# A change to a kernel

A Trainium2 kernel in Tile. Each change is traced through the code before it is run; then its result is given, and at the end why.

## The inputs

From the reference program:

~~~python
D_MODEL = 1024
BATCH = 1
SEQ = 1024
DEPTH = 1
GM_WIDTH = D_MODEL
GM_GROUPS = 8
GM_GROUP_DIM = GM_WIDTH // GM_GROUPS
GM_CHUNK = 128
SSM_D_INNER = 2 * D_MODEL
SSM_HEAD_DIM = 64
SSM_HEADS = SSM_D_INNER // SSM_HEAD_DIM
SSM_GROUPS = 8
SSM_HEADS_PER_GROUP = SSM_HEADS // SSM_GROUPS
SSM_STATE = 128
SSM_CONV = 4
SSM_CHUNK = 128
SSM_CONV_DIM = SSM_D_INNER + 2 * SSM_GROUPS * SSM_STATE
N_BRANCH = 2
SPLITS = (
    GM_WIDTH,
    2 * GM_WIDTH,
    3 * GM_WIDTH,
    3 * GM_WIDTH + SSM_D_INNER,
    3 * GM_WIDTH + SSM_D_INNER + SSM_CONV_DIM,
    3 * GM_WIDTH + SSM_D_INNER + SSM_CONV_DIM + SSM_HEADS,
    3 * GM_WIDTH + SSM_D_INNER + SSM_CONV_DIM + SSM_HEADS + D_MODEL,
)
N_IN = 3 * GM_WIDTH + SSM_D_INNER + SSM_CONV_DIM + SSM_HEADS + N_BRANCH * D_MODEL
EPS = 1e-6
kernel_name = "hybrid_gmlp_ssd_gated_merge"
_drawn_inputs = setup_inputs
def setup_inputs(seed: int = 0) -> dict:
    key = jax.random.key(seed)
    ks = jax.random.split(key, 24)
    nrm = jax.random.normal
    L, D = DEPTH, D_MODEL
    dt0 = jnp.exp(jax.random.uniform(ks[10], (L, SSM_HEADS), minval=np.log(1e-3), maxval=np.log(1e-1)))
    return {
        "x": nrm(ks[0], (BATCH, SEQ, D), jnp.float32),
        "c": nrm(ks[1], (BATCH, D), jnp.float32),
        "ada_w": nrm(ks[2], (L, D, 3 * D), jnp.float32) * D ** -0.5,
        "ada_b": 0.01 * nrm(ks[3], (L, 3 * D), jnp.float32),
        "norm_w": 1.0 + 0.1 * nrm(ks[4], (L, D), jnp.float32),
        "w_in": nrm(ks[5], (L, D, N_IN), jnp.float32) * D ** -0.5,
        "gm_ln_w": 1.0 + 0.1 * nrm(ks[6], (L, GM_WIDTH), jnp.float32),
        "gm_ln_b": 0.01 * nrm(ks[7], (L, GM_WIDTH), jnp.float32),
        "gm_ws": nrm(ks[8], (L, GM_GROUPS, GM_CHUNK, GM_CHUNK), jnp.float32) * GM_CHUNK ** -0.5,
        "gm_bs": 1.0 + 0.1 * nrm(ks[9], (L, GM_GROUPS, GM_CHUNK), jnp.float32),
        "conv_w": nrm(ks[11], (L, SSM_CONV, SSM_CONV_DIM), jnp.float32) * SSM_CONV ** -0.5,
        "conv_b": 0.01 * nrm(ks[12], (L, SSM_CONV_DIM), jnp.float32),
        "dt_bias": dt0 + jnp.log(-jnp.expm1(-dt0)),
        "a_log": jnp.log(jax.random.uniform(ks[13], (L, SSM_HEADS), minval=1.0, maxval=16.0)),
        "d_skip": 1.0 + 0.1 * nrm(ks[14], (L, SSM_HEADS), jnp.float32),
        "ssm_norm_w": 1.0 + 0.1 * nrm(ks[15], (L, SSM_D_INNER), jnp.float32),
        "w_proj_a": nrm(ks[16], (L, GM_WIDTH, D), jnp.float32) * GM_WIDTH ** -0.5,
        "w_proj_b": nrm(ks[17], (L, SSM_D_INNER, D), jnp.float32) * SSM_D_INNER ** -0.5,
        "w_out": nrm(ks[18], (L, D, D), jnp.float32) * D ** -0.5,
        "final_norm_w": 1.0 + 0.1 * nrm(ks[19], (D,), jnp.float32),
    }
def setup_inputs(seed=0):
    import zlib
    import numpy as np
    out = dict(_drawn_inputs(seed))
    spreads = {}
    factors = {'ada_b': 5.493,
     'gm_ln_w': 3.422,
     'gm_ln_b': 39.527,
     'conv_b': 24.003,
     'd_skip': 20.294,
     'gm_bs': 2.72}
    for name, (base, spread) in spreads.items():
        noise = np.random.default_rng([zlib.crc32(name.encode()), seed]).standard_normal(out[name].shape)
        drawn = base * np.exp(spread * noise) if base else spread * noise
        out[name] = __import__('jax').numpy.asarray(drawn.astype(out[name].dtype))
    for name, factor in factors.items():
        out[name] = (out[name] * factor).astype(out[name].dtype)
    return out
~~~

## The kernel

This version passes the check below. Parts that the changes do not touch are left out, as marked.

~~~python
from contextlib import ExitStack
import concourse.bass as bass
import concourse.tile as tile
from concourse import mybir
from concourse._compat import with_exitstack
from concourse.masks import make_identity
F32 = mybir.dt.float32
F32R = mybir.dt.float32r
I32 = mybir.dt.int32
AF = mybir.ActivationFunctionType
ALU = mybir.AluOpType
PSUM = bass.MemoryType.PSUM
# ... lines 13 to 15 left out
S = 1024
KT = D // P
NCH = S // P
NG = 8
HPG = 4
NH = 32
# ... lines 22 to 35 left out
):
# ... lines 37 to 48 left out
    v_d = dt_([NG, P, NCH * P], "v_d")
# ... lines 50 to 64 left out
    def mm(acc, l, r, first=True, last=True):
        pin(PE.matmul(acc, l, r, start=first, stop=last))
# ... lines 67 to 81 left out
    nhalf = cst([P, NCH], "nhalf")
    V.memset(nhalf, -0.5)
    def rsqrt(dst, v, tmp):
        V.tensor_scalar(dst.bitcast(I32), v.bitcast(I32), -0.5, float(0x5F3759DF),
                        op0=ALU.mult, op1=ALU.add)
        for _ in range(3):
            V.tensor_mul(tmp, dst, dst)
            V.scalar_tensor_tensor(tmp, tmp, -0.5, v, op0=ALU.mult, op1=ALU.mult)
            V.scalar_tensor_tensor(dst, tmp, 1.5, dst, op0=ALU.add, op1=ALU.mult)
# ... lines 91 to 98 left out
    dthq = cst([P, NCH * NH], "dthq")
    dde = cst([P, NCH * NH], "dde")
    nacs = cst([P, NCH * NH], "nacs")
    cd = cst([P, NCH * NH], "cd")
    ssq = cst([P, NG * NCH + 24], "ssq")
# ... lines 104 to 108 left out
    hpool = tc.tile_pool(name="hpool", bufs=1, reuse_waits="tile")
# ... lines 110 to 112 left out
    for nm in BN:
# ... lines 114 to 131 left out
    w4 = [w4p, 6]
    def wide(name, dt=F32):
        return w4[0].tile([P, S], dt, name=name, tag="w4", bufs=w4[1])
    with tc.tile_pool(name="p0", bufs=1, reuse_waits="tile") as p0:
# ... lines 136 to 140 left out
        xt = [p0.tile([P, D], F32, name=f"x{t}", tag=f"x{t}") for t in range(NCH)]
# ... lines 142 to 156 left out
        at = 0
# ... lines 158 to 184 left out
        load_x(range(4, NCH))
# ... lines 186 to 190 left out
        def warm(n):
            for _ in range(n):
# ... lines 193 to 198 left out
        pin(V.scalar_tensor_tensor(sc, sc, 1.0, par[:, 0:8], op0=ALU.add, op1=ALU.mult))
# ... lines 200 to 214 left out
        def modulation(n):
# ... lines 216 to 218 left out
            pin(V.scalar_tensor_tensor(md[:, 1:2], pm[:, 257:258], par[:, 24 + k : 25 + k], par[:, 8 + k : 9 + k],
                                       op0=ALU.add, op1=ALU.mult))
            mds[n] = md
        def transposes(n, h):
            k = KS[n]
            px = pxs[n, h] if n + h == 0 else ax(f"px{n}_{h}", "px")
# ... lines 225 to 227 left out
        def rows_of_h(n, h):
# ... lines 229 to 241 left out
            else:
                pin(V.tensor_scalar(hf, px, md[:, 1:2], md[:, 0:1], op0=ALU.mult, op1=ALU.add))
# ... lines 244 to 270 left out
        sq0 = p0.tile([P, NCH], F32, name="sq0", tag="sq0")
        rs = p0.tile([P, NCH], F32, name="rs", tag="rs")
# ... lines 273 to 275 left out
        def factors(a, b):
            bs = slice(a, b)
            pin(V.tensor_scalar(sq0[:, bs], sq0[:, bs], 1.0 / D, EPS, op0=ALU.mult, op1=ALU.add))
# ... lines 279 to 285 left out
        def squares(a, b):
# ... lines 287 to 289 left out
        squares(0, 3)
        squares(3, 4)
# ... lines 292 to 305 left out
        squares(4, 7)
        for t in (4, 5):
            normed(t, 0, V)
        squares(7, 8)
# ... lines 310 to 313 left out
        for _ in range(6):
# ... lines 315 to 323 left out
        for _ in range(2):
# ... lines 325 to 330 left out
        for _ in start:
            pass
        def prepare(n):
            a, b = halves(n)
            k = (n - 2) // 2
            def second():
                modulation_product(n)
                transposes(n, b)
                if n % 2 == 0:
                    dt_products(k)
                modulation(n)
                if n % 2:
                    t_sum(k, 3)
                rows_of_h(n, a)
                if n % 2 == 0:
                    t_sum(k, 0)
                rows_of_h(n, b)
                if n % 2:
                    t_part(k, "t3")
                    t_part(k, "t2")
                else:
                    t_sum(k, 1)
            if n == 2:
                return {
                    4: lambda: (transposes(1, 1), rows_of_h(1, 1), matvec(n)),
                    8: lambda: (transposes(n, a), second()),
                }
            return {2: lambda: (matvec(n), transposes(n, a)), 7: second}
# ... lines 359 to 368 left out
        for n in range(1, KT):
            todo = prepare(n + 1) if n + 1 < KT else {}
            for at, _ in enumerate(first_products(n), 1):
# ... lines 372 to 387 left out
    def first_gate(i):
# ... lines 389 to 391 left out
        later(2 + i, store, th_d[i * P : (i + 1) * P, :], sg)
    def small_parameters():
# ... lines 394 to 398 left out
        at = 0
# ... lines 400 to 403 left out
        later(4, small_parameters2, pkb)
    def small_parameters2(pkb):
        pp = bank("pp1")
# ... lines 407 to 413 left out
    def first_dt():
        dtt = wide("dtt")[:, 0:512]
        pin(V.tensor_copy(dtt, pd))
        later(2, store, dt_d, dtt)
    def bank(name):
        if pairs_done:
            pairs_done.append(name)
            if len(pairs_done) % 4 == 2:
                return psum.tile([P, 512], F32, name=name, tag="px", bufs=2)
        return psum.tile([P, 512], F32, name=name, tag="bk", bufs=6)
    tasks = []
    slot = [0]
    def later(delay, f, *a):
        tasks.append((slot[0] + delay, f, a))
    def run_tasks():
        slot[0] += 1
        due = [t for t in tasks if t[0] <= slot[0]]
        for t in due:
            tasks.remove(t)
            t[1](*t[2])
    def wt(name, tag, bufs, dt=F32R):
# ... lines 435 to 437 left out
        for nm, col, k0 in (("11", c1, 0), ("21", c2, 0), ("22", c2, 4), ("12", c1, 4)):
# ... lines 439 to 458 left out
    def product(ps, l, bn, first=True):
        (lh, ll), (rh, rl) = l, bop[bn]
# ... lines 461 to 464 left out
        run_tasks()
    pending, pairs_done = [], []
    def pair(name, ops, done1, done2, after=None, whole=False):
        keep = pin if name in first_c1 and not p2r else lambda i: i
        after = after or (lambda n: None)
        def out(f, *a):
            with tc.high_priority():
                keep(f(*a))
        def p2():
            pz = bank(f"z{name}")
# ... lines 475 to 478 left out
        c1 = first_c1.pop(name) if name in first_c1 else wide(f"c1{name}")
        out(A.copy, c1[:, 0:512], px)
        after(0)
        py = bank(f"y{name}")
# ... lines 483 to 487 left out
        if pending:
            pending.pop()()
# ... lines 490 to 516 left out
        else:
            pending.append(p4)
# ... lines 519 to 521 left out
    bst = gx.tile([P, NCH, 2, 6], F32, name="bst", tag="bst")
    mv = gx.tile([P, NCH, 2], F32, name="mv", tag="mv")
    vr = gx.tile([P, 3, NCH], F32, name="vr", tag="vr")
    def dt_part1():
# ... lines 526 to 529 left out
        later(2, dt_part1a, dtt, sm1, sm2)
    def dt_part1a(dtt, sm1, sm2):
        v3 = lambda t: t.rearrange("p (a b) -> p a b", a=NCH)
        bc = lambda t: t.unsqueeze(1).to_broadcast([P, NCH, NH])
        n = NCH * NH
        e, q, pl, dtr = (sm1[:, i] for i in range(4))
        dth, adt = sm2[:, 0], sm2[:, 1]
        pt = bank("pdtt")
# ... lines 538 to 543 left out
        V.tensor_tensor(v3(dtr), v3(pt[:, 0:n]), bc(dtb), op=ALU.add)
        V.scalar_tensor_tensor(e, dtr, -1.0, dtr, op0=ALU.mult, op1=ALU.max)
        A.activation(e, e, AF.Exp, scale=-1.0)
        later(2, dt_part1b, e, q, pl, dtr, dth, adt)
    def dt_part1b(e, q, pl, dtr, dth, adt):
# ... lines 549 to 553 left out
        later(2, dt_part1c, e, q, pl, dtr, dth, adt, (17, 15, 13, 11))
    def dt_part1c(e, q, pl, dtr, dth, adt, ms):
        for m in ms:
            V.scalar_tensor_tensor(pl, pl, 1.0 / m, q, op0=ALU.add, op1=ALU.mult)
        if ms[-1] == 11:
            later(2, dt_part1c, e, q, pl, dtr, dth, adt, (9, 7, 5, 3))
        else:
            later(2, dt_part1d, e, pl, dtr, dth, adt)
    def dt_part1d(e, pl, dtr, dth, adt):
        v3 = lambda t: t.rearrange("p (a b) -> p a b", a=NCH)
        bc = lambda t: t.unsqueeze(1).to_broadcast([P, NCH, NH])
        V.scalar_tensor_tensor(pl, pl, 1.0, e, op0=ALU.add, op1=ALU.mult)
        V.tensor_scalar(dtr, dtr, 0.0, 0.5, op0=ALU.max, op1=ALU.mult)
# ... lines 567 to 570 left out
        V.tensor_scalar_mul(dthq, dth, 2.0)
        later(8, dt_part2, dth, adt)
    def dt_part2(dth, adt):
        n = NCH * NH
        pa = bank("pacs")
# ... lines 576 to 579 left out
        V.tensor_add(dde, pa[:, n : 2 * n], nacs)
        A.activation(dde, dde, AF.Exp)
        V.tensor_mul(dde, dde, dthq)
        later(3, dt_part3)
    def dt_part3():
        act = wide("act")[0:NH, :]
        for q in range(2):
            pt = bank(f"pact{q}")
# ... lines 588 to 594 left out
    def mix_weights():
# ... lines 596 to 600 left out
        later(4, mix_weights2, wsn)
    def mix_weights2(wsn):
        nonlocal wst
        wst = gx.tile([P, NG, P], F32, name="wst", tag="wst")
        for q in range(2):
            pw = bank(f"pw{q}")
# ... lines 607 to 609 left out
        later(3, mix_weights3)
    def mix_weights3():
        for q in range(2):
            pr = bank(f"prs{q}")
            mm(pr, ones, wst[:, q * 4 : q * 4 + 4, :].rearrange("p a b -> p (a b)"))
            for i in range(4):
                g = q * 4 + i
                gs = slice(g * P, (g + 1) * P)
                V.scalar_tensor_tensor(bsb[:, gs], pr[:, i * P : (i + 1) * P], lnb[:, g : g + 1], bsb[:, gs],
                                       op0=ALU.mult, op1=ALU.add)
    gacc = [None]
    def gate_part(ks):
        if gacc[0] is None:
            gacc[0] = wide("gacc")
        for k in ks:
# ... lines 625 to 628 left out
            else:
                V.scalar_tensor_tensor(gacc[0], w, sc[:, k : k + 1], gacc[0], op0=ALU.mult, op1=ALU.add)
        if ks[-1] == KT - 1:
            gb = gm.tile([P, D], F32, name="gb", tag="bsb")
            load(gb, ada_b[:, 2048:3072].to_broadcast([P, D]))
            later(7, gate_part2, gb)
    def gate_part2(gb):
        for n in range(2):
            pg = bank(f"pg{n}")
# ... lines 638 to 641 left out
        for i in range(8):
            later(10 + 11 * i + 33 * (i > 5), gated_weights, gb, i)
    WO = {"b11": 0, "b21": 1, "b22": 2, "t3": 3, "t1": 4, "t4": 5, "t2": 6}
    def gated_weights(gb, i):
# ... lines 646 to 651 left out
        later(2, gated_products, i, r4, gb)
    def gated_products(i, r4, gb):
# ... lines 654 to 657 left out
        later(1, gated_parts, i, r4)
    def gated_parts(i, r4):
        gated_store(i, r4[:, 1:4], 0, 3)
        later(2, gated_sums, i, r4)
    def gated_sums(i, r4):
        for d, a, b in ((1, 0, 1), (0, 3, 0), (3, 3, 1), (2, 2, 3)):
            V.tensor_sub(r4[:, d], r4[:, a], r4[:, b])
        later(1, gated_store, i, r4, 3, 7)
# ... lines 666 to 671 left out
    def wb_load(i):
        k, j = halves_b[i]
        wbr[i] = raw = pre.tile([P, 4, 2 * P], F32, name=f"wbr{i}", tag="wbr")
        for k0, t in ((k, raw[:, 0:4:3]), (k + KT, raw[:, 1:3])):
            load(t, w_proj_b[k0 * P : (k0 + 1) * P, :].rearrange("p (b j c) -> p j b c", b=2, j=2)[:, j])
    def wb_parts(i, name, at, n, t):
        hl = pre.tile([P, n, 2, 2 * P], F32R, name=f"{name}{at}_{i}", tag=name)
        A.copy(hl[:, :, 0], t)
        later(1, wb_low, i, hl, at, n, t)
# ... lines 681 to 684 left out
    def wb_quarter(i):
        wb_parts(i, "wba", 4, 1, wbr[i][:, 2:3])
        later(1, wb_sums, i)
    def wb_sums(i):
        raw = wbr.pop(i)
# ... lines 690 to 695 left out
        later(2, wb_parts, i, "wbb", 2, 2, raw[:, 0:2])
    def v_block():
        V_OPS = (("p1", "b11", "x"), ("p5", "t1", "y"), ("p6", "t2", "x"), ("p3", "b22", "y"), ("p7", "t3", "x"),
                 ("p2", "b21", "y"), ("p4", "t4", "x"))
        units = [(nm, k) for nm, _, _ in V_OPS for k in range(4)]
        kept, wops, pair_of = {}, {}, {}
        early = 6
        def quadrant(nm, k):
            r, c = {"11": (0, 0), "21": (0, 1), "22": (4, 1), "12": (4, 0)}[nm]
            w = wt(f"av{nm}_{k}", "ws", 8, F32)
# ... lines 706 to 712 left out
        def operands(u):
            nm, k = units[u]
            q = pair_of.pop(u)
# ... lines 716 to 723 left out
            elif nm == "p3":
                t = kept.pop(k)
# ... lines 726 to 734 left out
        live, loaded = [0], [0]
        def ahead():
            while loaded[0] < len(units) and live[0] + (2 if units[loaded[0]][0] in ("p5", "p7") else 1) <= 8:
# ... lines 738 to 748 left out
        ps["x"] += [bank(f"vx{j}") for j in (2, 3)]
# ... lines 750 to 762 left out
        def emptied(nm):
            with tc.high_priority():
# ... lines 765 to 774 left out
            if nm in ("p3", "p7", "p2", "p4"):
                for i in range(2):
                    later(1 + i, finished, to, i)
        for u, (nm, k) in enumerate(units):
            _, bn, pn = V_OPS[u // 4]
            if u == 4:
                ps["y"] = [bank(f"vy{j}") for j in range(4)]
# ... lines 782 to 787 left out
            for i, n, j in at:
                (bh, bl), (wh, wl) = (bop[bn][v][units[i][1]] for v in range(2)), wops[i]
# ... lines 790 to 792 left out
            if u:
                wops.pop(u)
# ... lines 795 to 802 left out
            if k == 3:
                emptied(nm)
                if nm == "p3":
                    ps["y"] = [bank(f"vz{j}") for j in range(4)]
            run_tasks()
    def v_stats():
        for ch in range(NCH):
# ... lines 810 to 812 left out
        V.scalar_tensor_tensor(vr[:, 2, :], mv[:, :, 0], -1.0, vr[:, 1, :], op0=ALU.mult, op1=ALU.mult)
    vns = {}
    def mix_load(g):
        vns[g] = vn = wide(f"vm{g}")
        load(vn, v_d[g])
        for ch in range(NCH):
            cs = slice(ch * P, (ch + 1) * P)
            A.activation(vn[:, cs], vn[:, cs], AF.Identity, scale=vr[:, 1, ch : ch + 1], bias=vr[:, 2, ch : ch + 1])
    def mix(g):
        vn = vns.pop(g)
        ya = wide(f"ya{g}")
        gs = slice(g * P, (g + 1) * P)
        for q in range(2):
            pm = bank(f"mix{g}_{q}")
# ... lines 827 to 829 left out
            V.scalar_tensor_tensor(
                ya[:, q * 512 : (q + 1) * 512].rearrange("p (a b) -> p a b", a=4),
                pm.rearrange("p (a b) -> p a b", a=4), lnw[:, g : g + 1],
                bsb[:, gs].unsqueeze(1).to_broadcast([P, 4, P]), op0=ALU.mult, op1=ALU.add)
# ... lines 834 to 845 left out
    def conv_done(i, g, r):
        def done(cc):
            ac = wide(f"ac{i}")
            A.activation(ac, cc, AF.Identity, scale=conv_wt[:, 3, i : i + 1], bias=conv_bt[:, i : i + 1])
            for s in (1, 2, 3):
                V.scalar_tensor_tensor(ac[:, s:], cc[:, : S - s], conv_wt[:, 3 - s, i : i + 1], ac[:, s:],
                                       op0=ALU.mult, op1=ALU.add)
# ... lines 853 to 863 left out
            store(th_d[i * P : (i + 1) * P, :], cg)
        return done
    def gcol(i):
        return (COL_GA if i < 8 else COL_GB) + (i % 8) * P
    jobs = []
    convs = []
    for g in range(NG):
        convs.append((f"cb{g}", COL_XBC + (24 + g) * P, COL_XBC + (16 + g) * P,
                      conv_done(24 + g, g, 0), conv_done(16 + g, g, 1), None))
        convs.append((f"x{g}", COL_XBC + 2 * g * P, COL_XBC + (2 * g + 1) * P,
                      conv_done(2 * g, g, 2), conv_done(2 * g + 1, g, 3), None))
    light = []
    for g in range(NG):
        light.append((f"z{g}", COL_Z + 2 * g * P, COL_Z + (2 * g + 1) * P, z_done(g, 0), z_done(g, 1), None))
    gpairs = []
    for i in range(2, 16, 2):
        gpairs.append((f"g{i}", gcol(i), gcol(i + 1), gate_done(i), gate_done(i + 1), None))
    for g in range(NG):
        jobs.append(convs.pop(0))
        jobs.append((f"uz{g}", COL_ZG + g * P, COL_U + g * P, zg_done(g), u_done(g), g))
    light = [p for q in zip(light, gpairs[:5] + [None] * 3) for p in q if p]
    while convs:
        jobs.append(convs.pop(0))
        for _ in range(1 if len(convs) in (1, 4, 7) else 2):
            jobs.append(light.pop(0))
    tail = gpairs[5:]
    def fac(t, g, s):
# ... lines 891 to 897 stand in the diff
                i = f()
        else:
            i = f()
        last[key] = i.ins
        return i
    def beside_step():
        for w in work:
            if w[0] <= slot[0]:
                work.remove(w)
                w[1](*w[2:])
                return
    class Group:
        def __init__(self, g):
            self.g, self.pre, self.st, self.yz, self.y = g, {}, None, {}, {}
        def fetch(self, s):
            g, nm = self.g, f"{self.g}_{s}"
            n = nstep[0] % NSET
            nstep[0] += 1
            pool, b = (p2r, 2) if n < 2 else (p2q, NSET - 2)
            dcy = pool.tile([P, HPG, 2, P], F32, name=f"dcy{nm}", tag="dcy", bufs=b)
            load(dcy.rearrange("p h i l -> p (h i l)"),
                 acs_d[g, s].rearrange("h t -> (h t)").unsqueeze(0).to_broadcast([P, HPG * 256]))
            sl = pool.tile([P, 6, 256], F32, name=f"sl{nm}", tag="sl", bufs=b)
            load(sl, s_d[g][:, s])
            if n < 2:
                ea = p2r.tile([P, 2, 256], F32, name=f"ea{nm}", tag="ea", bufs=2)
            else:
                ea = turn(ea_r, f"ea{nm}", F32).rearrange("p (j t) -> p j t", j=2)
            self.pre[s] = (sl, dcy, ea)
        def mask(self, s):
            sl, dcy, ea = self.pre[s]
            for hh in range(2):
                link("A", lambda: A.activation(ea[hh * HD : (hh + 1) * HD],
                                               dcy.rearrange("p (j e) i l -> p e j (i l)", e=2)[hh * HD : (hh + 1) * HD, hh],
                                               AF.Exp))
            d8 = dcy.rearrange("p h i l -> p (h i) l")
            link("G", lambda: G.affine_select(out=d8, in_=d8, compare_op=ALU.is_ge, fill=-1e30, base=0,
                                pattern=[[0, 2 * HPG], [1, P]], channel_multiplier=-1))
        def decay(self, s):
            dcy, sub = self.pre[s][1], fac(nacs, self.g, s)
            for i in range(2):
                for h in range(HPG):
                    link("A", lambda: A.activation(dcy[:, h, i, :], dcy[:, h, i, :], AF.Exp,
                                                   bias=sub[:, i, h : h + 1]))
        def prep(self, s):
            g, nm = self.g, f"{self.g}_{s}"
            sl, dcy, ea = self.pre[s]
            px, pc = bank(f"px{nm}"), bank(f"pc{nm}")
            for i in range(2):
                tsl = slice(i * P, (i + 1) * P)
                mm(pc[:, i * P : (i + 1) * P], sl[:, 1, tsl], sl[:, 0, tsl])
                tp(pc[:, 256 + i * P : 256 + (i + 1) * P], sl[:, 1, tsl], ident)
# ... lines 950 to 990 stand in the diff
            if self.st is not None:
# ... lines 992 to 998 stand in the diff
            else:
                link("V", lambda: V.tensor_add(self.next, self.next, sp[:, i * 256 : (i + 1) * 256]))
            self.st = self.next
            self.sts.append(self.st)
        def back(self, s):
            sl = self.pre[s][0]
            yn = bank(f"yn{self.g}_{s}")
            for i in range(2):
                if self.sts[i] is not None:
                    for j in range(2):
                        mm(yn[:, j * 256 + i * P : j * 256 + (i + 1) * P], self.sts[i][:, j * P : (j + 1) * P],
                           sl[:, 0, i * P : (i + 1) * P])
            self.evacuate(s, self.y.pop(s), yn)
            if s % 2:
                self.post(s // 2)
        def evacuate(self, s, y1, yn):
            g, nm = self.g, f"{self.g}_{s}"
            sl, ea = self.pre[s][0], self.pre[s][5]
            if s % 2 == 0:
                self.yz[s // 2] = p2r.tile([P, 2, 512], F32, name=f"yz{nm}", tag="w4", bufs=4)
            yz = self.yz[s // 2][:, :, (s % 2) * 256 : (s % 2 + 1) * 256]
            m = turn(ym_r, f"ym{nm}", F32).rearrange("p (j t) -> p j t", j=2)
            t0 = 0 if s else P
            link("V", lambda: V.tensor_tensor(m[:, :, t0:], yn.rearrange("p (j l) -> p j l", j=2)[:, :, t0:], ea[:, :, t0:],
                                op=ALU.mult))
            link("G", lambda: G.tensor_add(y1[:, :, t0:], y1[:, :, t0:], m[:, :, t0:]))
            link("G", lambda: G.tensor_mul(yz, y1, sl[:, 4:6]))
        def post(self, q):
            g = self.g
            for j in range(2):
                store(yb_d[2 * g + j][:, q * 512 : (q + 1) * 512], self.yz[q][:, j])
            yz = self.yz[q]
            if g < NG - 2 or q == 0:
                later(8, self.squares, q, [yz[:, j] for j in range(2)])
            else:
                self.late = [yz[:, j] for j in range(2)]
                later(5, self.late_squares)
        def late_squares(self):
            sq = self.late
            for j in range(2):
                pin(A.activation(sq[j], sq[j], AF.Square))
            G.tensor_add(sq[0], sq[0], sq[1])
        def squares(self, q, sq):
            for j in range(2):
                link("A", lambda: A.activation(sq[j], sq[j], AF.Square))
# ... lines 1044 to 1050 stand in the diff
            pq, row = rows_bank[0](f"pq{g}_{q}"), (cwt, tri)[g % 2]
            for i in range(4):
                mm(pq[32 * i : 32 * i + 32, 0:P], ones[:, 0:32], sq[0][:, i * P : (i + 1) * P])
            keep = pin if late else lambda i: i
            with tc.high_priority():
                keep(V.tensor_scalar(row, pq[:, 0:P], 1.0 / 256, EPS, op0=ALU.mult, op1=ALU.add))
            keep(nc.scalar.dma_start(ms_d[g][:, q * 512 : (q + 1) * 512].rearrange("o (i p) -> (o i) p", p=P),
                                     row[0:P:32, :]))
            if q == 1 and not late:
                later(3, self.post3)
        def columns(self):
            return ssq[:, self.g * NCH : (self.g + 1) * NCH]
        def post3(self):
            load(self.columns(), ms_d[self.g].rearrange("o (p c) -> (o p) c", p=P))
            if self.g < NG - 2:
                work.append((slot[0] + 3, self.root))
        def root(self):
            f = lambda: G.tensor_tensor(self.columns(), self.columns(), nhalf, op=ALU.pow)
            if self.g < NG - 2:
                link("G", f)
                later(3, self.post4)
            else:
                f()
        def post4(self):
            store(rs_d[self.g].rearrange("o (p c) -> (o p) c", p=P), self.columns())
    groups = [Group(g) for g in range(NG)]
    rows_bank = [bank]
    order = [(2 * r + j, s) for r in range(NG // 2) for s in range(4) for j in range(2)]
    done_f, done_m, done_d = [0], [0], [0]
    def fetch(n):
        while done_f[0] < min(n, len(order)):
            g, s = order[done_f[0]]
            groups[g].fetch(s)
            done_f[0] += 1
    def masks(n):
        while done_m[0] < min(n, len(order)):
            g, s = order[done_m[0]]
            groups[g].mask(s)
            done_m[0] += 1
    def decays(n):
        while done_d[0] < min(n, len(order)):
# ... lines 1092 to 1104 stand in the diff
    later(216, dt_part1)
    later(25, small_parameters)
    later(30, mix_weights)
    for i in range(4):
        later(78 + (138 - 78) // 3 * i, gate_part, [2 * i, 2 * i + 1])
    yas, was, war, ya_raw, ya_tags = [], {}, {}, {}, {}
    room = [f"{nm}{v}{k}" for nm in BN for v in "hl" for k in range(4)]
    def take(name, tag=None, dt=F32R):
        return hp.tile([P, 512], dt, name=name, tag=tag or room.pop(0))
    def ring(n):
        return [room.pop(0) for _ in range(n)], [0]
    def turn(r, name, dt=F32R):
        tags, at = r
        at[0] += 1
        return take(name, tags[(at[0] - 1) % len(tags)], dt)
    def ya_load(k):
        ya_tags[k] = tags = [room.pop(0) for _ in range(4)]
        yh, yl = ([take(f"y{v}{k}{i}", tags[2 * n + i]) for i in range(2)] for n, v in enumerate("hl"))
        for i in range(2):
            load(f32(yl[i]), ya_d[k][:, i * 512 : (i + 1) * 512])
        ya_raw[k] = yh, yl
    def ya_operand(k):
        yh, yl = ya_raw[k]
        for i in range(2):
            pin(A.copy(yh[i], f32(yl[i])))
            pin(V.tensor_sub(yl[i], f32(yl[i]), f32(yh[i])))
        yas.append((yh, yl))
    war_r, wah_r, wal_r = [], [], []
    def wa_load(dd):
        war[dd] = []
        for i in range(2):
            wr = turn(war_r[0], f"wa{dd}_{i}", F32)
            load(wr.rearrange("p (k c) -> p k c", k=4),
                 w_proj_a[i * 512 : (i + 1) * 512, dd * P : (dd + 1) * P].rearrange("(k p) c -> p k c", p=P))
            war[dd].append(wr)
    def wa_block(dd):
        was[dd] = []
        for i, wr in enumerate(war.pop(dd)):
            wh, wl = turn(wah_r[0], f"wah{dd}_{i}"), turn(wal_r[0], f"wal{dd}_{i}")
            A.copy(wh, wr)
            was[dd].append((wh, wl, wr))
# ... lines 1146 to 1149 left out
    def beside(n):
        if n == 0:
            ya_load(0)
            ya_load(1)
        elif n == 1:
            for r, c in ((war_r, 2), (wah_r, 2), (wal_r, 2)):
                r.append(ring(c))
            wa_load(0)
            more = [room.pop(0) for _ in range(2)]
            room.extend(more)
        elif n < 5:
            ya_load(2 * n - 2)
            ya_load(2 * n - 1)
        if n == 4:
            for k in range(2):
                ya_operand(k)
            wa_block(0)
            wa_lows(0)
            for k in range(2, 6):
                ya_operand(k)
    todo = jobs + tail
    held = []
    NPRE = 16
    pre = None
    p2r = ps1 = psum = None
# ... lines 1175 to 1177 left out
        ps1 = tc.tile_pool(name="ps1", bufs=1, space=PSUM, reuse_waits="tile")
# ... lines 1179 to 1181 left out
    for n, (name, _, _, d1, d2, g) in enumerate(todo):
        if n == 0:
            later(5, stats)
        if n == NPRE:
            gxpool.__exit__(None, None, None)
            prepool = tc.tile_pool(name="prepool", bufs=1, side="right", reuse_waits="tile")
            pre = prepool.__enter__()
            wb_load(0)
            for i in range(len(halves_b)):
                if i:
                    later(9 * i, wb_load, i)
                later(4 + 9 * i, wb_quarter, i)
        if n == len(jobs):
            while tasks:
                run_tasks()
# ... lines 1197 to 1199 left out
            p2rpool = tc.tile_pool(name="p2r", bufs=1, side="right", reuse_waits="tile")
# ... lines 1201 to 1210 left out
        if g is not None:
            later(1 if g else 3, mix, g)
            if g + 1 < NG:
                later(7, mix_load, g + 1)
        if n + 1 == len(todo):
            pair(name, ops, lambda t: held.append((d1, t)), lambda t: held.append((d2, t)), beside, True)
# ... lines 1217 to 1220 left out
    p2qpool = tc.tile_pool(name="p2q", bufs=1, side="right", reuse_waits="tile")
    p2q = p2qpool.__enter__()
    def proj_a():
        for dd in range(KT):
# ... lines 1225 to 1227 left out
            for h in range(2):
                th = turn(tha_r, f"tha{dd}_{h}", F32)
                load(th, th_d[dd * P : (dd + 1) * P, h * 512 : (h + 1) * 512])
                ths.append(th)
                pms.append(bank(f"pma{dd}_{h}"))
# ... lines 1233 to 1245 left out
            for h in range(2):
                keep(V.scalar_tensor_tensor(ths[h], ths[h], 1.0, pms[h], op0=ALU.add, op1=ALU.mult))
            for h in range(2):
                keep(nc.scalar.dma_start(mt_d[dd][:, h * 512 : (h + 1) * 512], ths[h]))
    for r in (war_r, wah_r, wal_r):
        r[0][0].extend(room.pop(0) for _ in range(2))
    tha_r, ea_r, y1_r, ym_r = (ring(c) for c in (4, 3, 2, 2))
    st_tag = room.pop(0)
    st = take("st", st_tag, F32)
    st1 = [st[:, 0:256], st[:, 256:512]]
    st2 = [pool.tile([P, 256], F32, name=f"st2{i}", tag=f"st{i}") for i, pool in enumerate((p2x, p2q, p2q))]
    fetch(4)
    wa_load(1)
    fetch(5)
    while tasks:
        run_tasks()
    pairs_done.append("")
    for k in (6, 7):
        ya_operand(k)
    masks(3)
    decays(3)
    for f, t in held:
        f(t)
    masks(4)
    fill = proj_a()
    left = [3 * KT * KT]
    def draw(n):
        for _ in range(n):
            left[0] -= next(fill, 1) is None
    def item(f, s):
# ... lines 1276 to 1312 stand in the diff
        return [psb.tile([P, 512], F32, name=f"{name}{j}", tag=f"b{c}{j}") for j in range(4)]
    big_r = [0]
    def big(name, dt=F32):
        pool, tag, b = ((p2r, "dcy", 2), (p2q, "dcy", 3), (p2q, "dcy", 3), (p2q, "dcy", 3), (p2r, "w4", 4),
                        (p2r, "w4", 4), (p2r, "dcy", 2), (p2r, "w4", 4), (p2r, "w4", 4))[big_r[0] % 9]
        big_r[0] += 1
        return pool.tile([P, S], dt, name=name, tag=tag, bufs=b)
    tags_of = {}
    def slot_tile(name, dt=F32):
        tag = room.pop(0)
        t = hp.tile([P, 512], dt, name=name, tag=tag)
        tags_of[name] = tag
        return t
    def give(name):
        room.append(tags_of.pop(name))
    n_gate = [0]
    def gate_slot(name):
        n_gate[0] += 1
        pool, tag, b = ((p2x, "xd", 3), (p2x, "xe", 3), (p2r, "ea", 2), (p2x, "xd", 3), (p2x, "xe", 3), (p2x, "xd", 3),
                        (p2x, "xe", 3), (p2r, "ea", 2))[n_gate[0] % 8]
        return pool.tile([P, 512], F32, name=name, tag=tag, bufs=b)
    first, rest = room[:3], room[10:21]
    del room[10:21], room[:3]
    rb_r, bh_r, bl_r = (([first[n]] + [rest.pop(0) for _ in range(c)], [0]) for n, c in enumerate((3, 4, 4)))
    yt, rbs = {}, {}
    def y_load(n, h):
        hs = slice(h * 512, (h + 1) * 512)
        if n % 2 == 0:
            rbs[n // 2, h] = rb = turn(rb_r, f"rb{n}_{h}", F32)
            load(rb, rs_d[n // 2][:, hs].to_broadcast([P, 512]))
        yt[n, h] = t = slot_tile(f"yn{n}_{h}")
        load(t, yb_d[n][:, hs])
    def y_norm(n, h):
        t = yt[n, h]
        V.scalar_tensor_tensor(t, t, snw[:, n : n + 1], rbs[n // 2, h], op0=ALU.mult, op1=ALU.mult)
# ... lines 1348 to 1351 left out
        nm, k = units[u]
        if nm in fresh:
# ... lines 1354 to 1356 left out
        if nm in WB:
# ... lines 1358 to 1362 left out
    def operands(u):
        nm, k = units[u]
        if nm in fresh:
# ... lines 1366 to 1375 left out
        hi, lo = turn(bh_r, f"{nm}bh{k}"), turn(bl_r, f"{nm}bl{k}")
# ... lines 1377 to 1380 left out
        if nm not in WB:
            a, raw = aops[u], raws.pop(u)
# ... lines 1383 to 1394 left out
    def multiply(u, ps):
        nm, k = units[u]
        first = nm in ("p1", "p5", "p2", "p3")
        a, (bh, bl) = aops.pop(u), bops.pop(u)
# ... lines 1399 to 1404 left out
    def gate_load(b, h):
        hs = slice(h * 512, (h + 1) * 512)
        th, ma = gate_slot(f"tg{b}_{h}"), gate_slot(f"ma{b}_{h}")
# ... lines 1408 to 1411 left out
    def place(name):
        if not places and m_sl:
            pool, b = m_sl.pop(0)
            t = pool.tile([P, 3, 512], F32R, name=f"m{name}", tag="sl", bufs=b)
            places.extend(t[:, i] for i in range(3))
        return (places.pop(0), None) if places else (slot_tile(name, F32R), name)
    def leave(p):
        ap, name = p
        if name is None:
            places.append(ap)
# ... lines 1422 to 1425 left out
    def split(nm, j, last=True):
        t, name = raw.pop((nm, j)) if last else raw[nm, j]
# ... lines 1428 to 1431 left out
        if last and name:
            give(name)
    def merged(b, h, c, name):
        th, ma = gates.pop((b, h))
        j, dst = b % 4, th if c is None else c
        acc = psx[j] if c is None else c
        V.scalar_tensor_tensor(dst, th, 1.0, acc, op0=ALU.add, op1=ALU.mult)
        V.tensor_add(dst, dst, ma)
        nm = (("a11", "a21"), ("a12", "a22"))[b // 4][h]
# ... lines 1441 to 1445 left out
        elif nm == "a11":
            split(nm, j, False)
            raw["s3", j] = raw.pop(("a21", j))
            s3 = raw["s3", j][0]
            V.tensor_sub(s3, dst, s3)
            raw["s2", j] = raw.pop(("a11", j))
# ... lines 1452 to 1460 left out
    def wo_split(nm, j):
        hi, t = place(f"wh{nm}{j}"), wor.pop((nm, j))
# ... lines 1463 to 1475 left out
    draw(left[0] - 8)
    groups[6].post2(1, groups[6].late[:1])
    for u in range(LOAD):
# ... lines 1479 to 1481 left out
        if u == 3:
            draw(left[0] - 3)
            groups[7].post2(1, groups[7].late[:1])
    draw(left[0] + 1)
    room.extend(tag for k in (KT - 2, KT - 1) for tag in ya_tags[k])
    for tags, _ in (war_r[0], wah_r[0], wal_r[0], tha_r):
# ... lines 1488 to 1496 left out
    for u, (nm, k) in enumerate(units):
        if k == 0:
            if nm == "p1":
                first = {t: psb.tile([P, 512], F32, name=f"{t}p", tag=f"b{t}") for t in ('y1', 'x0', 'x1', 'y3', 'y0', 'x2', 'x3', 'y2')}
# ... lines 1501 to 1506 left out
        if nm == "p1" and k == 2:
            for tags, _ in (y1_r, ym_r):
                room.extend(tags)
        if nm == "p1" and k in (1, 4):
            for late in groups[NG - 2 :]:
                late.post4() if k == 4 else late.post3()
            if k == 1:
                for late in groups[NG - 2 :]:
# ... lines 1515 to 1523 left out
        if nm in ("p7", "p2", "p4") and k % 2 == (nm != "p4"):
            merged(*more.pop(0))
        if k == KT - 1:
            for j in range(4):
                with tc.high_priority():
                    if nm in ("p1", "p3", "p5"):
                        t = slot_tile(f"{nm}_{j}")
# ... lines 1531 to 1534 left out
                    elif nm == "p5":
                        V.tensor_add(sums["p3", j], sums["p3", j], sums["p5", j])
                        more.append((j, 1, sums["p3", j], f"p3_{j}"))
                    elif nm == "p7":
                        V.tensor_add(sums["p5", j], sums["p5", j], psx[j])
                        more.append((4 + j, 1, sums["p5", j], f"p5_{j}"))
                    elif nm == "p2":
                        V.tensor_add(sums["p1", j], sums["p1", j], psy[j])
                        more.append((j, 0, sums["p1", j], f"p1_{j}"))
# ... lines 1544 to 1546 left out
    part = dthq[:, 0:16]
    def inv_root(n, w):
        t, y, v = (dde[:, 8 * i + n : 8 * i + n + w] for i in range(3))
        V.tensor_add(t, part[:, n : n + w], part[:, 8 + n : 8 + n + w])
        V.tensor_scalar(t, t, 1.0 / D, EPS, op0=ALU.mult, op1=ALU.add)
        V.tensor_scalar(y.bitcast(I32), t.bitcast(I32), -0.5, float(0x5F3759DF), op0=ALU.mult, op1=ALU.add)
        V.tensor_scalar_mul(v, t, -0.5)
        for _ in range(3):
            V.tensor_mul(t, y, y)
            V.tensor_mul(t, t, v)
            V.scalar_tensor_tensor(y, t, 1.5, y, op0=ALU.add, op1=ALU.mult)
        return y
    def out_products(ps, nm, bn, j, t, cs, first):
        tsl = slice(t * P, (t + 1) * P)
        (ah, al), (bh, bl) = opa[nm, j], [p[0] for p in opb[bn, j]]
# ... lines 1562 to 1564 left out
    def used(nm, bn, j):
        for p in freed.pop((nm, j)) + opb.pop((bn, j)):
            leave(p)
    def collect(t, c, ps, done):
        cs = slice(c * 512, (c + 1) * 512)
        r = rows[t]
        with tc.high_priority():
# ... lines 1572 to 1576 left out
    def finish(t, y):
        r = rows[t]
        if t < 4:
            pin(A.mul(r[:, 512:1024], r[:, 512:1024], y))
            pin(V.scalar_tensor_tensor(r[:, 0:512], r[:, 0:512], y, fnw[:, 0:512], op0=ALU.mult, op1=ALU.mult))
        else:
            V.scalar_tensor_tensor(r, r, y, fnw, op0=ALU.mult, op1=ALU.mult)
        nc.sync.dma_start(out[t * P : (t + 1) * P, :], r)
    def root(t):
        v, y = (dde[:, 8 * i + t : 8 * i + t + 1] for i in range(2))
        pin(V.tensor_add(v, part[:, t : t + 1], part[:, 8 + t : 9 + t]))
        pin(V.tensor_scalar(v, v, 1.0 / D, EPS, op0=ALU.mult, op1=ALU.add))
# ... lines 1589 to 1599 left out
    for nm, bn, pn, first, t0, c, done in PRODUCTS:
# ... lines 1601 to 1603 left out
        def beside(j):
            if nm == "s1":
                fourth(j)
            for b in LOADS.get(nm, ()):
                wo_load(b, j)
            if nm == "a11" and j < 3:
                row_load(5 + j)
            if (na, j) in raw:
                split(na, j)
            for b in SPLITS.get(nm, ()):
                wo_split(b, j)
        if nm == "a11":
            for j in range(4):
                for t in range(4):
                    out_products(ps[t], nm, bn, j, t, whole, first)
                used(nm, bn, j)
                beside(j)
# ... lines 1621 to 1627 left out
        for t in range(4):
            for j in range(4):
                out_products(ps[t], nm, bn, j, t, whole, first)
                if t == 3:
                    used(nm, bn, j)
            collect(t0 + t, c, ps[t], done)
            beside(t)
# ... lines 1635 to 1644 left out
    for t in range(3):
# ... lines 1646 to 1652 left out
        elif t == 1:
            y1 = root(1)
# ... lines 1655 to 1657 left out
    finish(1, y1)
    last_add(3, acc["x"][3][:, 0:256], lo, dde[:, 32:33])
    y2 = root(2)
    pin(G.tensor_mul(r[:, lo], r[:, lo], fnw[:, lo]))
    pin(V.scalar_tensor_tensor(dde[:, 33:34], dde[:, 32:33], D * EPS, part[:, 11:12], op0=ALU.add, op1=ALU.add))
    last_add(3, acc["y"][3][:, 0:256], hi, part[:, 3:4])
    finish(2, y2)
    v, y = dde[:, 34:35], dde[:, 35:36]
    pin(V.tensor_scalar(v, part[:, 3:4], dde[:, 33:34], 1.0 / D, op0=ALU.add, op1=ALU.mult))
# ... lines 1667 to 1669 left out
    pin(V.scalar_tensor_tensor(r[:, hi], r[:, hi], y, fnw[:, hi], op0=ALU.mult, op1=ALU.mult))
# ... lines 1671 to 1680 left out
def kernel(**inputs):
# ... lines 1682 to 1688 left out
    for name in _INS:
        a = _np.ascontiguousarray(inputs[name])
        arrays[f"in_{name}_dram"] = a
        args.append(nc.dram_tensor(f"in_{name}_dram", a.shape, _mybir.dt.from_np(a.dtype), kind="ExternalInput").ap())
    for i, (shape, dtype) in enumerate(_OUTS):
        dt = _mybir.dt.from_np(_np.dtype(dtype))
        args.append(nc.dram_tensor(f"out_{i}_dram", shape, dt, kind="ExternalOutput").ap())
# ... lines 1696 to 1700 left out
~~~

## The check

Each version is built for the chip and then run in the instruction-level simulator with its race detector on. The run must end, and the outputs must be finite and agree with the reference within bounds. A version can fail by a data race, a semaphore race, a deadlock, NaN or inf, wrong values, a read of memory that it has not written, or a refusal by the build. The simulator fills memory that was never written with NaN and refuses most reads of bytes that still belong to an earlier tile. Tile gives a tile its slot at its first write; tiles of one tag take their slots in the order in which the code first writes them, while other ready work may be reordered; a deadlock over slots is found when the kernel is built.

## Change 1, to the kernel above

~~~diff
--- before.py
+++ after.py
@@ -891,7 +891,7 @@
         return t.rearrange("p (c h) -> p c h", h=NH)[:, 2 * s : 2 * s + 2, HPG * g : HPG * (g + 1)]
     NSET = 5
     nstep = [0]
-    work, last = [], {}
+    work, last, posts = [], {}, []
     def link(key, f):
         if key in last:
             with tc.issue_after(last[key]):
@@ -950,41 +950,41 @@
                 tp(px[:, i * 256 : i * 256 + P], sl[:, 2, tsl], ident)
                 tp(px[:, i * 256 + P : i * 256 + 256], sl[:, 3, tsl], ident)
             x4 = px.rearrange("p (i h w) -> p i h w", i=2, h=HPG)
-            xs = []
             d3 = dcy.rearrange("p h i l -> p h (i l)")
             link("V", lambda: V.tensor_tensor(d3, d3, pc[:, 0:256].unsqueeze(1).to_broadcast([P, HPG, 256]), op=ALU.mult))
-            for v, f in (("xd", dthq), ("xe", dde)):
+            def scaled(v, f):
                 t = p2x.tile([P, 512], F32, name=f"{v}{nm}", tag=v, bufs=3)
                 link("V", lambda: V.tensor_tensor(t.rearrange("p (i h w) -> p i h w", i=2, h=HPG), x4,
                                     fac(f, g, s).unsqueeze(3).to_broadcast([P, 2, HPG, HD]), op=ALU.mult))
-                xs.append(t)
+                return t
+            xd = scaled("xd", dthq)
             bn = p2x.tile([P, 256], F32, name=f"bn{nm}", tag="bn", bufs=3)
             link("A", lambda: A.copy(bn, pc[:, 256:512]))
-            self.pre[s] = (sl, dcy, bn, xs[0], xs[1], ea)
-        def front(self, s):
-            g, nm = self.g, f"{self.g}_{s}"
+            self.pre[s] = [sl, dcy, bn, xd, None, ea]
+            self.rest = lambda: scaled("xe", dde)
+        def prep2(self, s):
+            self.pre[s][4] = self.rest()
+        def inside(self, s):
+            nm = f"{self.g}_{s}"
             sl, dcy, bn, xd, xe, ea = self.pre[s]
-            yi = bank(f"yi{nm}")
+            self.yi = yi = bank(f"yi{nm}")
             for i in range(2):
                 for h in range(HPG):
                     j, hh = h // 2, h % 2
                     mm(yi[hh * HD : (hh + 1) * HD, j * 256 + i * P : j * 256 + (i + 1) * P],
                        xd[:, i * 256 + h * HD : i * 256 + (h + 1) * HD], dcy[:, h, i, :])
-            sp = bank(f"sp{nm}")
-            two = s < NCH // 2 - 1
+        def increments(self, s):
+            sl, dcy, bn, xd, xe, ea = self.pre[s]
+            self.sp = sp = bank(f"sp{self.g}_{s}")
             self.sts = [self.st]
-            for i in range(2 if two else 1):
+            for i in range(2 if s < NCH // 2 - 1 else 1):
                 mm(sp[:, i * 256 : (i + 1) * 256], bn[:, i * P : (i + 1) * P], xe[:, i * 256 : (i + 1) * 256])
-            self.add_state(s, 0, sp)
-            if two:
-                self.mul_state(s, 1)
-            y1 = turn(y1_r, f"y1{nm}", F32).rearrange("p (j t) -> p j t", j=2)
+        def skip(self, s):
+            g, sl = self.g, self.pre[s][0]
+            self.y[s] = y1 = turn(y1_r, f"y1{g}_{s}", F32).rearrange("p (j t) -> p j t", j=2)
             for j in range(2):
                 link("V", lambda: V.scalar_tensor_tensor(y1[:, j], sl[:, 2 + j], dskt[:, 2 * g + j : 2 * g + j + 1],
-                                           yi[:, j * 256 : (j + 1) * 256], op0=ALU.mult, op1=ALU.add))
-            self.y[s] = y1
-            if two:
-                self.add_state(s, 1, sp)
+                                           self.yi[:, j * 256 : (j + 1) * 256], op0=ALU.mult, op1=ALU.add))
         def mul_state(self, s, i):
             n = order.index((self.g, s))
             self.next = (st1[n % 2], st2[n % 3])[i]
@@ -992,7 +992,8 @@
                 v3 = lambda t: t.rearrange("p (h w) -> p h w", h=HPG)
                 link("G", lambda: G.tensor_mul(v3(self.next), v3(self.st),
                                  fac(cd, self.g, s)[:, i].unsqueeze(2).to_broadcast([P, HPG, HD])))
-        def add_state(self, s, i, sp):
+        def add_state(self, s, i):
+            sp = self.sp
             if self.st is None:
                 self.mul_state(s, i)
                 link("V", lambda: V.tensor_copy(self.next, sp[:, 0:256]))
@@ -1044,7 +1045,7 @@
             work.append((slot[0] + 3, self.sum, q, sq))
         def sum(self, q, sq):
             link("G", lambda: G.tensor_add(sq[0], sq[0], sq[1]))
-            later(3, self.post2, q, sq[:1])
+            later(2, posts.append, (self, q, sq[:1]))
         def post2(self, q, sq):
             g = self.g
             late = g >= NG - 2 and q
@@ -1092,13 +1093,16 @@
             g, s = order[done_d[0]]
             groups[g].decay(s)
             done_d[0] += 1
+    def prep(n):
+        g, s = order[n]
+        groups[g].prep(s)
+        groups[g].prep2(s)
     def start_ssd():
         fetch(2)
         for n in range(2):
             later(3 + 5 * n, masks, n + 1)
             later(4 + 5 * n, decays, n + 1)
-            g, s = order[n]
-            later(13 + n, groups[g].prep, s)
+            later(13 + n, prep, n)
     def stats():
         v_stats()
         mix_load(0)
@@ -1276,37 +1280,64 @@
         with tc.high_priority():
             f(s)
         run_tasks()
-    def ahead_of(n):
+    def each(n, f, *a):
+        for m in (n, n + 1):
+            if m < len(order):
+                g, s = order[m]
+                getattr(groups[g], f)(s, *a)
+    def fronts(n):
+        decays(n + 3)
+        each(n, "inside")
+        while posts:
+            p, q, sq = posts.pop(0)
+            p.post2(q, sq)
+        each(n, "increments")
+        each(n, "skip")
+        each(n, "add_state", 0)
+        second(n)
+        masks(n + 5)
+    def second(n):
+        g, s = order[n]
+        if s < NCH // 2 - 1:
+            groups[g].mul_state(s, 1)
+            groups[g].add_state(s, 1)
+    def beside(n):
         with tc.high_priority():
-            decays(n + 3)
-            if n + 1 < len(order) and order[n + 1][1]:
-                groups[order[n + 1][0]].mul_state(order[n + 1][1], 0)
-            for _ in range(1 if n < 29 else 2):
+            decays(n + 4)
+            for _ in range(2 if n < 28 else 4):
                 beside_step()
-            masks(n + 4)
-    def step(n, *fs):
-        for f in fs:
-            item(getattr(groups[order[n][0]], f), order[n][1])
+    def each_back(n):
+        for m in (n, n + 1):
+            g, s = order[m]
+            groups[g].back(s)
+            if m == n:
+                second(n + 1)
+    def preps(n):
+        each(n, "prep")
+        each(n, "prep2")
+    def next_states(n):
+        if n < len(order) and order[n][1]:
+            each(n, "mul_state", 0)
     draw(6)
-    for n in range(2):
-        step(n, "front")
-        ahead_of(n)
-        draw(10)
-    for n in range(len(order)):
-        if n > 1:
-            step(n, "front")
-            ahead_of(n)
-            draw(6 if n == 2 else 4 + n % 2)
-        step(n, "back")
-        if n == 1:
-            draw(4)
-        if n + 2 < len(order):
-            step(n + 2, "prep")
-        fetch(n + 6)
-    while tasks or work:
+    for n in range(0, len(order), 2):
+        item(fronts, n)
+        beside(n)
+        draw(10 if n == 0 else 3)
+        item(each_back, n)
+        with tc.high_priority():
+            next_states(n + 2)
+        fetch(n + 7)
+        item(preps, n + 2)
+        run_tasks()
+        draw(12 if n == 0 else 6 + n // 2 % 3 % 2)
+        run_tasks()
+    while tasks or work or posts:
         draw(2)
         run_tasks()
         beside_step()
+        while posts:
+            p, q, sq = posts.pop(0)
+            p.post2(q, sq)
     room.extend(ea_r[0] + [st_tag])
     room.extend(tag for k in range(KT - 2) for tag in ya_tags[k])
     def banks(name, c):
~~~

### Trace

1. The diff, hunk by hunk.
- `posts` is a new list beside `work` and `last`.
- `Group.prep` makes `xd` and keeps `xe` for `prep2`, through `self.rest`. `front` becomes `inside` (bank `yi`), `increments` (bank `sp`) and `skip` (ring `y1_r`).
- `add_state` reads `self.sp`.
- `sum` appends to `posts` after 2 slots, where it called `post2` after 3.
- A helper `prep(n)` serves `start_ssd`.
- The main loop takes steps in pairs: `fronts`, `beside`, `each_back`, `next_states`, `fetch(n + 7)`, `preps`, two bare `run_tasks()`. The tail also empties `posts`.

2. Names and arguments. `self.pre[s]` is a three-element tuple until `prep`, which makes it a list of six. `mask` unpacks three before that, and `evacuate` reads index 5 after it. Two neighbouring steps belong to different groups, so `self.rest`, `self.yi` and `self.sp` are not overwritten by the partner. `later(2, posts.append, (self, q, sq[:1]))` passes one tuple, unpacked as three. The new `beside` is bound after `pair(..., beside, True)` has received the old object. All of this closes.

3. Input sets. Are five enough? At n=0, `masks(5)` meets `fetch(5)`. After back of 0 and 1, `fetch(7)` loads steps 5 and 6 into sets 0 and 1. At n=2, `masks(7)` finds step 6 fetched, and `fetch(9)` takes sets 2 and 3 after back of 2 and 3. At n=30 `min` and the bound in `each` stop everything. `decays(n + 4)` stands before `preps(n + 2)`, which needs steps n+2 and n+3. `ea_r` has three slots for sets 2 to 4. This closes.

4. States. Does `st2[n % 3]` lose a value? n=0 writes `st2[0]` and n=1 writes `st2[1]`. n=2 writes `st2[2]`, then back(2) reads `st2[0]`, and only then does `second(3)` write `st2[0]`. back(3) reads `st2[1]`. n=4 writes `st2[1]`; back(4) reads `st2[2]` before `second(5)` writes it. n=6 and 7 have s=3 and form one state each. At n=8 `self.st` is None, so `tensor_copy` starts `st1[0]`. `next_states(n + 2)` writes `st1` after both backs. The values hold.

5. PSUM. In `fronts` the PE opens yi, yi, perhaps pq banks, then sp, sp, beside two `pma` banks held across draws. Every fourth call takes tag "px" with two bufs. Could a held pma, yi and a later sp all carry it? Possibly, but yi is released by `skip` on V, which depends on `inside` and not on that sp, so the wait clears. In `preps` the four banks are consecutive and hold one "px". `xd` and `xe` have three slots, and step 3 takes the slot that step 0 has finished with. No cycle arises here.

6. `yz` tiles: `p2r.tile([P, 2, 512], ..., tag="w4", bufs=4)`, one per group and half, made at even s. Order: steps 0 and 1 make (0,0),(1,0); steps 4 and 5 make (0,1),(1,1); step 8 makes (2,0), the fifth. The last reader of (0,0) is the pq matmul in `post2`. Does that come before back(8)?

7. Slots per pair. Each `item` runs tasks once, giving three, and two bare calls make five. Let iteration k begin at slot 5k: `fronts` at 5k, `beside` and `each_back` at 5k+1, `preps` at 5k+2, end at 5k+5. The printed `draw` only calls `next(fill)`; part of `proj_a` is left out, so a tick inside it cannot be excluded.
- k=1: back(2) and back(3) run at slot 6. `post(0)` queues `later(8, self.squares...)`, due at 14.
- k=2: slot 14 runs `squares`, which puts `(slot[0] + 3, self.sum...)` = 17 in `work`.
- k=3: `beside(6)` runs at slot 16. `w[0] <= slot[0]` is 17 <= 16, false. Nothing is taken.
- k=4: `fronts(8)` at slot 20 finds `posts` empty. `beside(8)` at 21 runs the sums, and the appends are due at 23. `each_back(8)` at 21 writes yz(2,0).
- k=5: `fronts(10)` at 25 finally calls `post2` for (0,0).

The old loop gave three slots per step: post at 7, squares at 15, work at 18, sum in `ahead_of(6)` at 19, `post2` at 22, ahead of back(8) at 25. The fourth slot was free in time there.

8. Could reordering rescue it? yz(2,0) is first written by `link("G", ... G.tensor_mul(yz, y1, sl[:, 4:6]))` in back(8). It waits for yz(0,0), and so for the pq matmul in `fronts(10)`. After that blocked G instruction, `second(9)` issues `G.tensor_mul` through `link("G", ...)`, held behind it by `issue_after`. Its `V.tensor_add` then waits, and the linked V chain behind it holds the `xd` multiply of prep(10). `inside(10)` needs that `xd`. The pq matmul follows `inside(10)` in the pinned PE stream, and its bank follows yi11 in first-write order. The circle closes: yz(2,0), state of 9, xd10, yi10, pq(0,0), yz(0,0). Other ready work does not cut it.

9. The tail. `while tasks or work or posts` empties all three lists, and groups 6 and 7 with q=1 still go through `late_squares`. No further fault there.

10. Weighing. State rotation, input sets and banks hold. The fault found is slot pressure on tag "w4": the sum misses `beside(6)` by one slot, and five `yz` tiles are live with four bufs. It depends on program order and not on timing, so the build should meet a deadlock over slots first. The doubt left is a possible `run_tasks` in the omitted lines of `proj_a`.

Verdict before the run: it deadlocks (chance of passing: 27 in 100).

### Result

The version deadlocked.

~~~text
DeadlockException: Deadlock detected!
Tile wah4_1_9450 (needed by I-9452, InstTensorCopy from kernel.py::1148) is waiting for a slot of tag 't1h3' of pool 'hpool' (bufs=1); all of that tag's slots are held by wah2_1_8578.
Tile sl3_2_9069 (needed by I-9070, InstDMACopy from kernel.py::72) is waiting for a slot of tag 'sl' of pool 'p2q' (bufs=3); all of that tag's slots are held by sl2_0_8616, sl2_2_8924, sl3_0_8761.
Tile wal4_0_9448 (needed by I-9535, InstTensorTensor from kernel.py::1152) is waiting for a slot of tag 't1l0' of pool 'hpool' (bufs=1); all of that tag's slots are held by wal2_0_8576.
Tile px3_1_9092 (needed by I-9096, InstMatmult from kernel.py::68) is waiting for a slot of tag 'bk' of pool 'ps1' (bufs=6); all of that tag's slots are held by pc2_1_9078, pc3_1_9093, pma2_0_8887, pma2_1_8890, sp3_0_9008, yn3_0_9057.
Tile yz2_0_9050 (needed by I-9054, InstTensorTensor from kernel.py::1026) is waiting for a slot of tag 'w4' of pool 'p2r' (bufs=4); all of that tag's slots are held by yz0_0_8412, yz0_2_8740, yz1_0_8422, yz1_2_8752.
If the tiles on a line above must be live at the same time, raise bufs= for their tag or give some of them another tag.
  line 1727, in kernel: with _tile.TileContext(nc, schedule_with_timeline_sim=True) as tc:
~~~

## Trying a fix

Step 7 names the fault: `yz2_0_9050` (I-9054) waits for tag 'w4', bufs=4, held by `yz0_0_8412`, `yz0_2_8740`, `yz1_0_8422` and `yz1_2_8752`. The repair must make the sums due by `beside(6)`; a delay of 7 in `post` supplies the one missing slot.

~~~diff
--- before.py
+++ after.py
@@ -1031,5 +1031,5 @@
             yz = self.yz[q]
             if g < NG - 2 or q == 0:
-                later(8, self.squares, q, [yz[:, j] for j in range(2)])
+                later(7, self.squares, q, [yz[:, j] for j in range(2)])
             else:
                 self.late = [yz[:, j] for j in range(2)]
~~~

Squares queued at slot 6 run at 13, both sums are due at 16 in `beside(6)`, and the appends at 18 precede `fronts(8)` at 20, before `yz2_0`. The same spacing serves every later half, and sums precede competing roots in `work`. The new risk is PSUM: two `pma`, two `yi`, two `pq` and two `sp` banks fill all eight, but `pq` and `yi` drain without `sp`. A second hidden fault remains possible. Chance of passing: 77 in 100.

The patched version passed the check.

The run confirms that one slot less is enough for the check; the patched version was not run on a chip. The patch cures the fault and gives up one slot of delay before `squares`, nothing of the change. "must" is too strong: by the same count, two calls of `beside_step` at slot 17, after `each_back(6)`, would take both sums with the old delay of 8 and put the appends at 19, still before `fronts(8)` at 20. That variant was not run. "every later half" is false: groups 6 and 7 use `late_squares` for q=1 and reach `post2` in the tail for q=0.

## Why change 1 failed

A new tile of a full tag can first be written only when the last access to an earlier one has finished. The code sets this by `bufs=4` and by the program order of `post2` and `back`; the build reports the cycle. Before the change, `sum` queued `post2` itself and each single step passed three slots, so the reader was issued ahead of the next group's first write.

On a chip. The build stops while the instructions are being ordered, so no program exists and nothing reaches a chip.

The trace in hindsight. Steps 6 and 7 decided it: the fifth `yz`, and 17 against 16. Both recount correctly. Step 8 reached the ring through yi10; the message shows the PE stream stopped earlier, at px3_1 on `bk`, so the ring that stopped the build keeps the links yz(2,0), the state of 9 and pq(0,0), but likely passes through the full `bk` tag where the trace put xd10 and yi10.

Steps 7 and 10 rested on the left-out part of `proj_a` having no tick; the stop at yz2_0 agrees with that. Step 5's bank question is answered as well: `bk` fills in the failing version, but the patched version passed with a one-slot change to the delay and the same banks.

To carry over. When a loop is regrouped so that slots per trip change and a release is issued only at fixed points, recount each `later` delay to the trip that issues the last reader, and compare it with the trip that first writes the next tile of that tag.
